# A change to a kernel

A Trainium2 kernel in Tile. Each change is traced through the code before it is run; then its result is given, and at the end why.

## The inputs

From the reference program:

~~~python
D_MODEL = 2048
BATCH = 1
SEQ = 256
DEPTH = 2
POOL_WINDOWS = (2, 4, 8, 16)
N_POOL_GROUPS = len(POOL_WINDOWS)
POOL_GROUP_DIM = D_MODEL // N_POOL_GROUPS
HEAD_DIM = 128
N_HEADS = D_MODEL // HEAD_DIM
DILATED_BRANCHES = ((128, 1), (512, 4), (2048, 16))
ATTN_BLOCK = 128
D_FF = 128 * ((8 * D_MODEL // 3 + 127) // 128)
CONV_WIDTH = 3
N_A_LAYERS = DEPTH // 2
N_B_LAYERS = DEPTH - N_A_LAYERS
DEEPNORM_ALPHA = (2.0 * DEPTH) ** 0.25
DEEPNORM_BETA = (8.0 * DEPTH) ** -0.25
LN_EPS = 1e-5
NEG_INF = -1e30
kernel_name = "yoco_pool_dilated_attn_convffn_deepnorm"
_drawn_inputs = setup_inputs
def setup_inputs(seed: int = 0) -> dict:
    key = jax.random.key(seed)
    ks = jax.random.split(key, 20)
    f32 = jnp.float32
    D, G, C, F = D_MODEL, N_POOL_GROUPS, POOL_GROUP_DIM, D_FF
    def nrm(k, shape, scale):
        return jax.random.normal(k, shape, f32) * scale
    return {
        "x": nrm(ks[0], (BATCH, SEQ, D), 1.0),
        "pool_w_in": nrm(ks[1], (N_A_LAYERS, D, D), D ** -0.5),
        "pool_w_grp": nrm(ks[2], (N_A_LAYERS, G, C, C), C ** -0.5),
        "pool_scale": 1.0 + nrm(ks[3], (N_A_LAYERS, D), 0.1),
        "pool_w_out": nrm(ks[4], (N_A_LAYERS, D, D), D ** -0.5 * DEEPNORM_BETA),
        "attn_w_q": nrm(ks[5], (N_B_LAYERS, D, D), D ** -0.5),
        "attn_w_o": nrm(ks[6], (N_B_LAYERS, D, D), D ** -0.5 * DEEPNORM_BETA),
        "shared_w_k": nrm(ks[7], (D, D), D ** -0.5),
        "shared_w_v": nrm(ks[8], (D, D), D ** -0.5 * DEEPNORM_BETA),
        "ffn_w_up": nrm(ks[9], (DEPTH, D, 2 * F), D ** -0.5 * DEEPNORM_BETA),
        "ffn_conv_w": nrm(ks[10], (DEPTH, CONV_WIDTH, 2 * F), CONV_WIDTH ** -0.5),
        "ffn_conv_b": nrm(ks[11], (DEPTH, 2 * F), 0.02),
        "ffn_w_down": nrm(ks[12], (DEPTH, F, D), F ** -0.5 * DEEPNORM_BETA),
        "ln1_g": 1.0 + nrm(ks[13], (DEPTH, D), 0.02),
        "ln1_b": nrm(ks[14], (DEPTH, D), 0.02),
        "ln2_g": 1.0 + nrm(ks[15], (DEPTH, D), 0.02),
        "ln2_b": nrm(ks[16], (DEPTH, D), 0.02),
    }
def setup_inputs(seed=0):
    import zlib
    import numpy as np
    out = dict(_drawn_inputs(seed))
    spreads = {}
    factors = {'ffn_conv_b': 8.0}
    for name, (base, spread) in spreads.items():
        noise = np.random.default_rng([zlib.crc32(name.encode()), seed]).standard_normal(out[name].shape)
        drawn = base * np.exp(spread * noise) if base else spread * noise
        out[name] = __import__('jax').numpy.asarray(drawn.astype(out[name].dtype))
    for name, factor in factors.items():
        out[name] = (out[name] * factor).astype(out[name].dtype)
    return out
~~~

## The kernel

This version passes the check below. Parts that the changes do not touch are left out, as marked.

~~~python
import math
from contextlib import ExitStack
import concourse.bass as bass
import concourse.tile as tile
from concourse import mybir
from concourse._compat import with_exitstack
from concourse.masks import make_identity
F32 = mybir.dt.float32
F32R = mybir.dt.float32r
I32 = mybir.dt.int32
AF = mybir.ActivationFunctionType
OP = mybir.AluOpType
AX = mybir.AxisListType
D = 2048
T = 256
P = 128
NQ = 4
FF = 5504
NF = FF // P
ALPHA = 4.0 ** 0.25
EPS = 1e-5
SP_AHEAD = 3
WARM = 5
WARM2 = 2
LD_AHEAD = 5
NEG = -1e30
@with_exitstack
def trunk(ctx: ExitStack, tc: tile.TileContext, x, pool_w_in, pool_w_grp, pool_scale, pool_w_out,
# ... lines 29 to 31 left out
    V, A, PE = nc.vector, nc.scalar, nc.tensor
    ctx.enter_context(tc.manual_schedule())
    const = ctx.enter_context(tc.tile_pool(name="const", bufs=1))
    rawp = ctx.enter_context(tc.tile_pool(name="rawp", bufs=3))
    wp = ctx.enter_context(tc.tile_pool(name="wp", bufs=SP_AHEAD + 1))
    xcp = ctx.enter_context(tc.tile_pool(name="xcp", bufs=7))
    hp = ctx.enter_context(tc.tile_pool(name="hp", bufs=5))
    lnp = ctx.enter_context(tc.tile_pool(name="lnp", bufs=1))
    psp = ctx.enter_context(tc.tile_pool(name="psp", bufs=8, space=bass.MemoryType.PSUM))
    def bank(nm):
        return psp.tile([P, 512], F32, name=nm, tag="ps")
    units = []
    state = {"loaded": 0, "split": 0, "done": 0}
    raw, wh, wl = {}, {}, {}
    pending, before = [], {}
    def pieces(i, nk):
        return [slice(k, k + 1) for k in range(nk)] if i < 4 else [slice(0, nk)]
    def do_load(i, part=None):
        src = units[i][0]
        if src is None:
            return
        nk, n = src.shape[0] // P, src.shape[1]
        if not part:
            raw[i] = rawp.tile([P, nk, n], F32, name=f"raw{i}", tag="raw")
        rows = src.rearrange("(k p) n -> p k n", p=P)
        ks = pieces(i, nk)
        for s in ks if part is None else ks[1:] if part else ks[:1]:
            nc.sync.dma_start(raw[i][:, s], rows[:, s])
    def do_split(i):
        if len(units[i]) > 3:
            return split_sums(i, units[i][3])
        r = raw.pop(i)
        shape = [P, r.shape[1], r.shape[2]]
        wh[i] = wp.tile(shape, F32R, name=f"wh{i}", tag="wh")
        wl[i] = wp.tile(shape, F32R, name=f"wl{i}", tag="wl")
        for j, s in enumerate(pieces(i, r.shape[1])):
            A.copy(wh[i][:, s], r[:, s])
            V.tensor_tensor(wl[i][:, s], r[:, s], wh[i][:, s].bitcast(F32), OP.subtract)
            if i == 0 and j == 0:
                x_quad(0, (1,))
    B1, B2, N1, N2 = slice(0, 2), slice(2, 4), slice(0, 256), slice(256, 512)
    def split_sums(i, kind):
        h = wh[i] = wp.tile([P, 4, 512], F32R, name=f"wh{i}", tag="wh")
        l = wl[i] = wp.tile([P, 4, 512], F32R, name=f"wl{i}", tag="wl")
# ... lines 76 to 92 left out
    def ahead(i):
        while state["loaded"] < min(len(units), i + LD_AHEAD + 1):
            do_load(state["loaded"])
            state["loaded"] += 1
        n = max(0, min(i - 1, SP_AHEAD) if i > 2 else 0)
        while state["split"] < min(len(units), i + n + 1):
            do_split(state["split"])
            state["split"] += 1
    def later(n, fn):
        if n == 0:
            fn()
        else:
            pending.append([n, fn])
    def run_units(upto):
        while state["done"] < upto:
# ... lines 108 to 118 left out
            for p in ready:
                p[1]()
            if post is not None:
                post()
            state["done"] += 1
    XW = T + 2
    def mm_quad(xq, ps, first, last, mode, mid, shifted):
        def go(h, l):
# ... lines 127 to 135 left out
            for i, (k, m) in enumerate(order):
                c = slice(m * P, (m + 1) * P)
                st, sp = first and k == 0, last and k == nk - 1
                if mode == "ab":
                    PE.matmul(ps[m], h[:, k, c], q[:, k, :, :T], start=st, stop=False)
                    PE.matmul(ps[m][:, :T], l[:, k, c], q[:, k, 0, :T], start=False, stop=sp and not shifted)
                else:
                    PE.matmul(ps[m][:, :n], h[:, k, c], q[:, k, 0, :n], start=st, stop=False)
                    PE.matmul(ps[m][:, :n], h[:, k, c], q[:, k, 1, :n], start=False, stop=False)
                    PE.matmul(ps[m][:, :n], l[:, k, c], q[:, k, 0, :n], start=False, stop=sp and not shifted)
                if sp and shifted:
                    PE.matmul(ps[m][:, :T], neg1, ST["cs"], start=False, stop=True)
                if mid is not None and i == 7:
                    mid()
        return go
    def group(w, r0s, c0, ncol, xqs, post, mode="ab", mids=(), shifted=False):
        ps = []
        for j, (r0, nr) in enumerate(r0s):
            last = j == len(r0s) - 1
            units.append((w[r0:r0 + nr, c0:c0 + ncol],
                          mm_quad(xqs[j], ps, j == 0, last, mode, mids[j] if j < len(mids) else None, shifted),
                          (lambda: post(ps)) if last else None))
    def group_tm(w, r0s, c0, ncol, xqs, post, apart=False, seven=(), early=None):
        ps, held = [], []
        def leave():
            early(*ps[2:4])
        def opened():
            ps.extend([bank("t0"), bank("t1")])
            if seven:
                ps.extend([bank("s2"), bank("s3")])
        opening, closing = (min(seven), max(seven)) if seven else (None, None)
        def mk_seven(kind, j):
            fst, fin, op, cl = j == 0, j == len(r0s) - 1, j == opening, j == closing
            def go(h, l):
                if kind == "a" and fst:
                    opened()
                x, sums = xqs[j](), seven[j]()
                def a(k, t):
                    return lambda hl, kk: x[:, k + kk, hl, t * P:t * P + P]
                def sm(i):
                    return lambda hl, kk: sums[i][hl][:, kk, :]
# ... lines 177 to 190 left out
        def go_t(h, l, q, t, j, to=None, c=slice(0, 512)):
            nk = h.shape[1]
            s = slice(t * P, t * P + P)
            to = ps[t] if to is None else to
            for k in range(nk):
                xh, xl = q[:, k, 0, s], q[:, k, 1, s]
                PE.matmul(to, xh, h[:, k, c], start=j == 0 and k == 0, stop=False)
                PE.matmul(to, xh, l[:, k, c], start=False, stop=False)
                PE.matmul(to, xl, h[:, k, c], start=False, stop=j == len(r0s) - 1 and k == nk - 1)
        def mk(j):
            def go(h, l):
# ... lines 202 to 205 left out
                held.append((h, l, xqs[j]()))
                if not apart:
                    for t in range(2):
                        go_t(*held[-1], t, j)
                    return
                go_t(*held[-1], 0, j)
                if j == len(r0s) - 1:
                    post(0, ps[0])
                    for half in range(2):
# ... lines 215 to 219 left out
        def done():
            if not apart:
                post(0, ps[0])
                if len(seven) < len(r0s):
                    post(1, ps[1])
                else:
                    post(1, ps[1], 0)
                for y, z in ST.pop("onto", ()):
                    nc.gpsimd.dma_start(y, z, accum_op=OP.add)
        for j, (r0, nr) in enumerate(r0s):
            src = w[r0:r0 + nr, c0:c0 + ncol]
            if j in seven:
                end = None if j < closing else leave if j < len(r0s) - 1 else lambda: (leave(), done())
                units.append((src, mk_seven("a", j), None, "a"))
                units.append((None, mk_seven("b", j), end, "b"))
                continue
            units.append((src, mk(j), done if j == len(r0s) - 1 else None))
    def quad_tile(nm):
        return xcp.tile([P, 4, 2, XW], F32R, name=nm, tag="xc")
    def lo_part(dst, src, n):
        V.tensor_tensor(dst[:, 0:n, 1, :T], src, dst[:, 0:n, 0, :T].bitcast(F32), OP.subtract)
    def split_act(dst, src):
        n = src.shape[1]
        A.copy(dst[:, 0:n, 0, :T], src)
        lo_part(dst, src, n)
    rows4 = [(512 * j, 512) for j in range(4)]
    pools = {}
    H, XC, XP, ST = {}, {}, {}, {}
    vec, cvec, gbx = [], [], {}
    ident = const.tile([P, P], F32, name="ident")
    onesd = const.tile([P, P], F32, name="onesd")
    neg1 = const.tile([P, P], F32R, name="neg1")
    ones4 = const.tile([P, P], F32R, name="ones4")
    epst = const.tile([P, 1], F32, name="epst")
    inv = const.tile([P, 1, 16], F32, name="inv")
    cnt = const.tile([P, 3, P], F32, name="cnt")
    negm = const.tile([P, 3, P], F32, name="negm")
    xsrcs = [lambda j=j: XC[j] for j in range(4)]
    psrcs = [lambda j=j: XP[j] for j in range(4)]
    def resid_last(c, first, lay, which, after):
        def post(ps):
            for m in range(4):
# ... lines 262 to 270 left out
            if c == 0:
                s = fold(H[0], None, "S0", F32R)
                later(1, lambda: shift(s, first, lay, which))
            elif c < 3:
                n = 3 if c == 1 and not first else 1
                later(n, lambda: stats(c))
                later(n + 1, lambda: xp(c, lay, which))
            else:
                folds(3)
                xp(3, lay, which)
                later(1, lambda: chain(ps[0], lay, which, after))
        return post
    def square(q, m):
        if m == 0:
            ST["sq"] = lnp.tile([P, 4, T], F32, name="sq", tag="sq")
        A.activation(ST["sq"][:, m:m + 2], H[q][:, m:m + 2], AF.Square)
    def fold(src, acc, nm, dt=F32):
        t2 = lnp.tile([P, 2, T], F32, name="fold2", tag="fold2")
        V.tensor_tensor(t2, src[:, 0:2, :], src[:, 2:4, :], OP.add)
        t1 = lnp.tile([P, T], dt, name=nm, tag=nm if acc is None and dt == F32 else "f1")
        V.tensor_tensor(t1, t2[:, 0, :], t2[:, 1, :], OP.add)
        if acc is None:
            return t1
        V.tensor_tensor(acc, acc, t1, OP.add)
        return acc
    def folds(q):
        ST["S"] = fold(H[q], ST["S"], "S")
        ST["Q"] = fold(ST["sq"], ST["Q"], "Q")
    def stats(q):
        square(q, 0)
        square(q, 2)
        folds(q)
    def shift(s, first, lay, which):
        ps = bank("shift")
        PE.matmul(ps[:, :T], ones4, s, start=True, stop=True)
        cs = lnp.tile([P, T], F32R, name="cs", tag="cs")
# ... lines 307 to 310 left out
        def one():
            V.tensor_tensor(H[0], H[0], cb, OP.subtract)
            if first:
                pre(1)
            stats(0)
        def two():
            xp(0, lay, which)
            if first:
                pre(2)
                pre(3)
        def pre(q):
            V.scalar_tensor_tensor(H[q], H[q], ALPHA, cb, op0=OP.mult, op1=OP.subtract)
        later(1, one)
        later(2, two)
    def xp(q, lay, which):
        g0 = 32 * which
        XP[q] = t = quad_tile("xp")
        for m in range(4):
            g = vec[lay][:, g0 + 4 * q + m:g0 + 4 * q + m + 1]
            A.activation(t[:, m, 0, :T], H[q][:, m, :], AF.Copy, scale=g)
            V.scalar_tensor_tensor(t[:, m, 1, :T], H[q][:, m, :], g, t[:, m, 0, :T].bitcast(F32),
                                   op0=OP.mult, op1=OP.subtract)
        A.copy(t[:, :, :, T:], gbx[lay, which][:, 4 * q:4 * q + 4].bitcast(F32))
    def chain(ps, lay, which, after):
        PE.matmul(ps[:, :T], onesd, ST["S"], start=True, stop=True)
        PE.matmul(ps[:, T:], onesd, ST["Q"], start=True, stop=True)
        rm = lnp.tile([P, 4, T], F32, name="rm", tag="sq")
# ... lines 338 to 341 left out
        A.activation(var, var, AF.Sqrt, bias=epst)
# ... lines 343 to 346 left out
        def norm(q):
            V.tensor_tensor(H[q], H[q], rb, OP.mult)
            V.tensor_tensor(H[q], H[q], mb, OP.subtract)
        def affine(q):
            XC[q] = quad_tile("xc")
            for m in range(4):
                j = 4 * q + m
                A.activation(H[q][:, m, :], H[q][:, m, :], AF.Identity,
                             scale=vec[lay][:, g0 + j:g0 + j + 1], bias=vec[lay][:, g0 + 16 + j:g0 + 17 + j])
            A.copy(XC[q][:, :, 0, :T], H[q])
        def lo(q):
            lo_part(XC[q], H[q], 4)
            if after is not None:
                later((8, 11, 14, 17)[q], lambda: after(q))
        norm(0)
        for q in range(4):
            if q > 0:
                later(1 + q, lambda q=q: lo(q - 1))
            later(1 + q, lambda q=q: affine(q))
            if q < 3:
                later(1 + q, lambda q=q: norm(q + 1))
        later(5, lambda: lo(3))
    def norm_evac(ps, nb, dst):
        wgb = lnp.tile([P, 4, 2], F32, name="wgb", tag="wgb", bufs=2)
        for m in range(nb):
            A.copy(wgb[:, m, :], ps[m][:, T:XW])
        for m0 in range(0, nb, 2):
            ts = [(m, dst(m)) for m in range(m0, min(nb, m0 + 2))]
            for m, t in ts:
                V.tensor_tensor(t, ps[m][:, :T], ST["rs"], OP.mult)
            for m, t in ts:
                V.scalar_tensor_tensor(t, ST["mr"], wgb[:, m, 0:1], t, op0=OP.mult, op1=OP.subtract)
                A.activation(t, t, AF.Identity, scale=-1.0, bias=wgb[:, m, 1:2])
    def turns(mark, n, nb):
        a, b = units[mark:mark + n], units[mark + n:mark + n + nb]
        units[mark:mark + n + nb] = a[:n - 1] + b[:1] + a[n - 1:] + b[1:]
    def add_last(w, rows, srcs, first, lay, which, after=None):
        for c in range(4):
            group(w, rows, 512 * c, 512, srcs, resid_last(c, first, lay, which, after),
                  mode="a" if c == 3 else "ab", shifted=c > 0 and not first)
    PADW = 16
    pooled_q, mixed_q = {}, {}
    def pool_post(g):
        def post(ps):
            pp = pools["pool"]
            w = 2 << g
            p = pools["pb"][g % 2]
            for m in range(4):
                A.copy(p[:, m, PADW:], ps[m][:, :T])
                if g < 3:
                    V.tensor_tensor(p[:, m, PADW:], p[:, m, PADW:], ps[m][:, T:], OP.add)
            cur, lo, sh = p, 0, 1
            while sh < w:
                nxt = pp.tile([P, 4, PADW + T], F32, name="sw", tag="sw", bufs=2)
                V.tensor_tensor(nxt[:, :, lo + sh:], cur[:, :, lo + sh:], cur[:, :, lo:PADW + T - sh], OP.add)
                cur, lo, sh = nxt, lo + sh, 2 * sh
            po = pp.tile([P, 4, PADW + T], F32, name="po", tag="sw", bufs=2)[:, :, :T]
            n = w - 1
            e = pp.tile([P, 4, 16], F32, name="edge", tag="edge", bufs=2)
            V.tensor_tensor(e[:, :, :n], cur[:, :, PADW:PADW + n], inv[:, :, :n].to_broadcast([P, 4, n]), OP.mult)
            V.tensor_tensor(po[:, :, :n], e[:, :, :n], p[:, :, PADW:PADW + n], OP.subtract)
            V.scalar_tensor_tensor(po[:, :, n:], cur[:, :, PADW + n:], 1.0 / w, p[:, :, PADW + n:],
                                   op0=OP.mult, op1=OP.subtract)
            def two():
                pooled_q[g] = quad_tile("pooled")
                split_act(pooled_q[g], po)
            later(1, two)
        return post
    def grp_post(g):
        def post(ps):
            mixed_q[g] = t = quad_tile("mixed")
            for m in range(4):
                sc = vec[0][:, 64 + 4 * g + m:65 + 4 * g + m]
                A.activation(t[:, m, 0, :T], ps[m][:, :T], AF.Copy, scale=sc)
                V.scalar_tensor_tensor(t[:, m, 1, :T], ps[m][:, :T], sc, t[:, m, 0, :T].bitcast(F32),
                                       op0=OP.mult, op1=OP.subtract)
        return post
    XIN = {}
    def x_quad(q, halves=(0, 1)):
        xin = XIN
        if halves[0] == 0:
            H[q] = hp.tile([P, 4, T], F32, name="h", tag="h")
            XC[q] = quad_tile("xc")
        for half in halves:
            ps = bank("xT")
            for kk in range(2):
                for t in range(2):
                    k = 2 * half + kk
                    PE.transpose(ps[:, kk * T + t * P:kk * T + t * P + P], xin[q, t][:, k * P:(k + 1) * P], ident)
            pv2 = ps.rearrange("p (k t) -> p k t", k=2)
            s = slice(2 * half, 2 * half + 2)
            A.copy(XC[q][:, s, 0, :T], pv2)
            V.tensor_tensor(XC[q][:, s, 1, :T], pv2, XC[q][:, s, 0, :T].bitcast(F32), OP.subtract)
            before.setdefault(min(q + 1, 3), []).append(lambda s=s, pv2=pv2: A.copy(H[q][:, s, :], pv2))
    def add_in(g, mids=()):
        group(pool_w_in[0], rows4, 512 * g, 512, xsrcs, pool_post(g), mode="a" if g == 3 else "ab", mids=mids)
    def add_grp(g):
        group(pool_w_grp[0, g], [(0, 512)], 0, 512, [lambda: pooled_q[g]], grp_post(g), mode="a")
    marks = []
    add_in(3, mids=[lambda q=q: x_quad(q) for q in (1, 2, 3)])
    add_in(2)
    add_grp(3)
    add_in(1)
    add_grp(2)
    add_in(0)
    add_grp(1)
    mark = len(units)
    add_last(pool_w_out[0], [(512 * j, 512) for j in (3, 2, 1, 0)], [lambda j=j: mixed_q[j] for j in (3, 2, 1, 0)],
             True, 0, 0, after=lambda q: to_tokens(q))
    outs = units[mark:]
    del units[mark:]
    units.extend(outs[:2])
    add_grp(0)
    units.extend([outs[2], outs[4], outs[3]] + outs[5:])
    marks.append(len(units))
    def ffn(lay):
        w_up, w_dn = ffn_w_up[lay], ffn_w_down[lay]
        gq, gates, xs = {}, {}, {}
        chunks = [(0, 3), (3, 6), (6, 8), (8, 11)]
        every = (0, 1, 2, 3)
        sevens = {q: every for q in range(8)}
        sevens[0] = sevens[3] = (2, 3)
        sets = {0: "C", 1: "A", 2: "B", 3: "C", 4: "A", 5: "B", 6: "A", 7: "B", 9: "A"}
        if lay == 1:
            sevens[9] = (0, 2)
        else:
            del sevens[7]
        free, done, own_at = {}, {}, {}
        def pads():
            u = pools["ffn"].tile([P, 4, 2 + T], F32, name="u", tag="t4")
            V.memset(u[:, :, 0:2], 0.0)
            return u
        def evac(ps, nb, mode):
            u = pads()
            if mode == "x":
                norm_evac(ps, nb, lambda m: u[:, m, 2:])
                return u
            for m in range(nb):
                A.copy(u[:, m, 2:], ps[m][:, T:])
                V.tensor_tensor(u[:, m, 2:], u[:, m, 2:], ps[m][:, :T], OP.add)
            return u
        def conv(u, blk0, nb, then, quick=False):
            cv = cvec[lay]
            c = pools["ffn"].tile([P, 4, T], F32, name="c", tag="t4")
            for m in range(nb):
                j = blk0 + m
                A.activation(c[:, m, :], u[:, m, 2:], AF.Identity, scale=cv[:, 2, j:j + 1], bias=cv[:, 3, j:j + 1])
            def tap(i, to):
                for m in range(nb):
                    j = blk0 + m
                    A.activation(to[:, m, :], u[:, m, i:i + T], AF.Copy, scale=cv[:, i, j:j + 1])
                V.tensor_tensor(c[:, :nb], c[:, :nb], to[:, :nb], OP.add)
            def second():
                tap(1, pools["ffn"].tile([P, 4, T], F32, name="a", tag="t4"))
            def third():
                tap(0, u[:, :, 0:T])
                then(c)
            for n, fn in ((1, second), (2, third)):
                later(0 if quick else n, fn)
        def gate_post(q, nb, mode):
            def post(ps):
                later(2 if mode == "x" else 0, lambda: gate_chain(q, nb, mode, ps))
            return post
        def gate_chain(q, nb, mode, ps):
                u = evac(ps, nb, mode)
                def gated(c):
                    def three():
                        A.activation(c[:, :nb], c[:, :nb], AF.Silu)
                        gates[q] = c
                    later(1, three)
                later(1, lambda: conv(u, 4 * q, nb, gated))
        def left_sums(q, s):
            where = sets[q]
            fp = pools["ffn"]
            pool, tag = {"A": (lnp, "sq"), "B": (hp, "h"), "C": (fp, "xsc")}[where]
            two = pool.tile([P, 2, 2, 2, P], F32R, name="xs01", tag=tag, bufs=1 if where == "C" else None)
            def apart():
                return [lnp.tile([P, 2, P], F32R, name=f"xs3{nm}", tag=nm) for nm in ("S", "Q")]
            if where == "B":
                one = apart()
            else:
                one = fp.tile([P, 2, 2, P], F32R, name="xs2", tag="xs" if where == "A" else "xsd", bufs=1)
                one = [one[:, 0], one[:, 1]]
            if q == 9:
                own = apart()
            else:
                own = [gq[q][:, 0:2, hl, P:T] for hl in range(2)]
            xs[q] = [[two[:, i, hl] for hl in range(2)] for i in range(2)] + [one, own]
            a11, a12, a21, a22 = (s[:, k:k + 2, t * P:t * P + P] for k, t in ((0, 0), (2, 0), (0, 1), (2, 1)))
            f = pools["ffn"].tile([P, 4, 2 + T], F32, name="f", tag="t4")[:, :, :T]
            d = [f[:, i].rearrange("p (k t) -> p k t", k=2) for i in range(4)]
            V.tensor_tensor(d[0], a21, a22, OP.add)
            V.tensor_tensor(d[1], d[0], a11, OP.subtract)
            V.tensor_tensor(d[2], a21, a11, OP.subtract)
            if q not in own_at:
                V.tensor_tensor(d[3], a12, d[1], OP.subtract)
            def rest():
                both = f[:, 0:2].rearrange("p s (k t) -> p s k t", k=2)
                halve([((two[:, :, 0], two[:, :, 1]), both), (one, d[2])] + [(own, d[3])] * (q not in own_at))
            def halve(vs):
                for v, src in vs:
                    A.copy(v[0], src)
                for v, src in vs:
                    V.tensor_tensor(v[1], src, v[0].bitcast(F32), OP.subtract)
            def last():
                f = pools["ffn"].tile([P, 4, 2 + T], F32, name="f", tag="t4")[:, :, :T]
                d = [f[:, i].rearrange("p (k t) -> p k t", k=2) for i in range(2)]
                for hl in range(2):
                    V.tensor_tensor(d[hl], gq[q][:, 2:4, hl, :P].bitcast(F32), two[:, 1, hl].bitcast(F32), OP.subtract)
                V.tensor_tensor(d[0], d[0], d[1], OP.add)
                halve([(own, d[0])])
            later(1, rest)
            if q in own_at:
                at(own_at[q], last)
        def val_post(q, nb, mode):
            def post(ps):
                later(1 if q == 0 else 0, lambda: val_chain(q, nb, mode, ps))
            return post
        def val_chain(q, nb, mode, ps):
            u = evac(ps, nb, mode)
            def valued(c):
                s = gates.pop(q)
                V.tensor_tensor(s[:, :nb], s[:, :nb], c[:, :nb], OP.mult)
                def three():
                    gq[q] = quad_tile("g")
                    split_act(gq[q], s[:, :nb])
                    if q in sevens:
                        left_sums(q, s)
                at(free.get(q, 0), three)
            after(done.get(q, 0) or state["done"] + (0 if q in (2, 5) or (q == 10 and lay == 0) else 1), lambda: conv(u, NF + 4 * q, nb, valued, q == 10))
        def after(u, fn):
            later(max(u - state["done"], 0), fn)
        def at(u, fn):
            later(max(u - state["done"], 1), fn)
        def up(q):
            nb = min(4, NF - 4 * q)
            x0 = q == 0
            mode = "x" if x0 else "ab"
            mark = len(units)
            group(w_up, rows4, 512 * q, nb * P, psrcs if x0 else xsrcs, gate_post(q, nb, mode),
                  mode=mode)
            group(w_up, rows4, FF + 512 * q, nb * P, xsrcs, val_post(q, nb, "ab"))
            us = units[mark:]
            del units[mark:]
            return us[:4], us[4:]
        def weave(us, ks):
            items = []
            for k in ks:
                if len(k) > 3 and k[3] == "b":
                    items[-1].append(k)
                else:
                    items.append([k])
            ends = []
            def put(item):
                units.extend(item)
                ends.append(len(units) - 1)
            for i, u in enumerate(us):
                if len(items) == 2 and i % 2 == 0:
                    put(items[i // 2])
                units.append(u)
                if len(items) > 2 and i > 0:
                    put(items[i - 1])
            return ends
        def down(n, last):
            qs = (7, 6) if n == 2 and lay == 0 else range(*chunks[n])
            rows = [(512 * q, min(512, FF - 512 * q)) for q in qs]
            srcs = [lambda q=q: gq[q] for q in qs]
            groups = []
            mark = len(units)
            for c in range(4):
                sv = {j: (lambda q=q: xs[q]) for j, q in enumerate(qs) if c in sevens.get(q, ())}
                group_tm(w_dn, rows, 512 * c, 512, srcs, tm_post(lay, n, c), apart=last and c == 3,
                         seven=sv, early=early_post(c, not last))
                groups.append(units[mark:])
                del units[mark:]
            return groups
        for q in range(3):
            for us in up(q):
                units.extend(us)
        for n in (0, 1):
            d = down(n, False)
            q = chunks[n + 1][0]
            ends = [weave(us, ks) for us, ks in zip(up(q) + up(q + 1), d)]
            free[q] = done[q + 1] = ends[3][-1]
            own_at[chunks[n][0]] = ends[1][0]
            if n == 0:
                for us in up(q + 2):
                    units.extend(us)
        d = down(2, False)
        for us, ks in zip(up(8) + up(9) + up(10), [()] + d + [()]):
            units.extend(us)
            units.extend(ks)
        free[9] = len(units) - 5
        mark = len(units)
        if lay == 0:
            rows = [(512 * q, min(512, FF - 512 * q)) for q in (8, 9, 10)]
            add_last(w_dn, rows, [lambda q=q: gq[q] for q in (8, 9, 10)], False, 0, 1)
            turns(mark, 3, 3)
        else:
            groups = down(3, True)
            for g in groups:
                units.extend(g)
            turns(mark, len(groups[0]), len(groups[1]))
    HT = {}
    def to_tokens(q):
        if q == 0:
            ST["hb"] = hp.tile([P, 4, T], F32, name="hb", tag="h")
        hb = ST["hb"]
        hf = hb.rearrange("p m t -> p (m t)")
        V.transpose(hf.rearrange("p (t m c) -> p m t c", t=2, m=4), H[q].rearrange("p m (t c) -> p m t c", t=2))
        def to():
            HT[q] = hp.tile([P, 4, T], F32, name="ht", tag="h").rearrange("p a t -> p (a t)").rearrange(
                "p (t c) -> p t c", t=2)
            return HT[q].rearrange("p t c -> p (t c)")
        moves(hf, to)
    def moves(fr, to):
        fr = fr.rearrange("p (k b j) -> p b k j", k=8, b=4)
        dst = []
        def part(i, n):
            if i == 0:
                dst.append(to().rearrange("p (k a j) -> p a k j", k=8, a=4))
            for ab in range(i, i + n):
                a, b = ab // 4, ab % 4
                nc.sync.dma_start(dst[0][32 * b:32 * b + 32, a], fr[32 * a:32 * a + 32, b])
        for k, (i, n) in enumerate(((0, 6), (6, 5), (11, 5))):
            later(k + 1, lambda i=i, n=n: part(i, n))
    def to_features(c):
        hb = hp.tile([P, 4, T], F32, name="hb", tag="h")
        hf = hb.rearrange("p m t -> p (m t)")
        V.transpose(hf.rearrange("p (m t c) -> p t m c", m=4, t=2), HT[c].rearrange("p t (m c) -> p t m c", m=4))
        def to():
            H[c] = hp.tile([P, 4, T], F32, name="h", tag="h")
            return H[c].rearrange("p m t -> p (m t)")
        moves(hf, to)
    def early_post(c, by_dma):
        def post(p16, p75):
            w = lnp.tile([P, 512], F32, name="w", tag="fold2")
            u = lnp.tile([P, 256], F32, name="u3", tag="f1")
# ... lines 685 to 689 left out
            if by_dma:
                u5 = lnp.tile([P, 256], F32, name="u5", tag="cs")
# ... lines 692 to 701 left out
    def tm_post(lay, n, c):
        parts = [slice(0, 256), slice(256, 512)]
        first, last = n == 0, n == 3
        def post(t, ps, half=None):
            y = HT[c][:, t, :]
            if lay == 0 and n == 2 and t == 1:
                later(3, lambda: to_features(c))
            if half is None and first:
# ... lines 710 to 715 left out
            else:
                V.tensor_tensor(y[:, parts[half]], y[:, parts[half]], ps[:, :256], OP.add)
            if not last:
                return
            if c == 0 and t == 0:
                ST["bn"] = lnp.tile([P, 2, 8, 6], F32, name="bn", tag="cs")
            for i in range(2) if half is None else (half,):
                V.bn_stats(ST["bn"][:, t, 2 * c + i, :], y[:, parts[i]])
            if c == 2 and t == 1:
                for nm, w in (("g", ln2_g), ("b", ln2_b)):
                    r = rawp.tile([P, 4, 512], F32, name=nm, tag="raw")
# ... lines 727 to 733 left out
        def store(by, cc, t, c=slice(0, 512)):
            by.dma_start(out[0, t * P:(t + 1) * P, 512 * cc:512 * cc + 512][:, c], HT[cc][:, t, c])
        def early():
            for t in range(2):
                for cc in range(3):
                    z = HT[cc][:, t, :]
                    V.tensor_tensor(z, z, ST["g"][:, cc, :], OP.mult)
        def finish0():
            mv = lnp.tile([P, 6], F32, name="mv", tag="mv", bufs=2)
# ... lines 743 to 749 left out
            w = lnp.tile([P, 2, 512], F32, name="w", tag="sq")
# ... lines 751 to 756 left out
            t = lnp.tile([P, 512], F32, name="w2", tag="fold2")
            V.scalar_tensor_tensor(t, g[2], mv[:, 4:5], b[2], op0=OP.mult, op1=OP.add)
            V.scalar_tensor_tensor(z[2], z[2], mv[:, 3:4], t, op0=OP.mult, op1=OP.add)
            for cc in (2, 0, 1):
                store(nc.sync, cc, 0)
        def finish1():
            mv = lnp.tile([P, 6], F32, name="mv", tag="mv", bufs=2)
            V.bn_aggr(mv[:, 0:2], ST["bn"][:, 1])
            z = [HT[cc][:, 1, :] for cc in range(4)]
            g, b = [ST["g"][:, cc, :] for cc in range(4)], [ST["b"][:, cc, :] for cc in range(4)]
            ps = [bank("gb") for cc in range(3)]
            for cc in range(3):
                PE.matmul(ps[cc], ident, b[cc], start=True, stop=False)
            A.activation(mv[:, 2:3], mv[:, 1:2], AF.Sqrt, bias=epst)
            V.reciprocal(mv[:, 3:4], mv[:, 2:3])
            V.scalar_tensor_tensor(mv[:, 4:5], mv[:, 0:1], -1.0, mv[:, 3:4], op0=OP.mult, op1=OP.mult)
            dg = lnp.tile([P, P], F32, name="dg", tag="f1")
            V.tensor_scalar(dg, ident, mv[:, 4:5], None, op0=OP.mult)
            for cc in range(3):
                PE.matmul(ps[cc], dg, g[cc], start=False, stop=True)
            V.scalar_tensor_tensor(z[3], z[3], mv[:, 0:1], g[3], op0=OP.subtract, op1=OP.mult)
            V.scalar_tensor_tensor(z[3], z[3], mv[:, 3:4], b[3], op0=OP.mult, op1=OP.add)
            store(nc.scalar, 3, 1)
            for cc in range(2):
                V.scalar_tensor_tensor(z[cc], z[cc], mv[:, 3:4], ps[cc], op0=OP.mult, op1=OP.add)
                store((nc.sync, nc.scalar)[cc], cc, 1)
            for by, c in zip((nc.sync, nc.scalar), parts):
                V.scalar_tensor_tensor(z[2][:, c], z[2][:, c], mv[:, 3:4], ps[2][:, c], op0=OP.mult, op1=OP.add)
                store(by, 2, 1, c)
        return post
    ffn(0)
    marks.append(len(units))
    scale = 1.0 / math.sqrt(P)
    qk, pr, oq, pT, vts = {}, {}, {}, {}, {}
    def v_tile(c):
        if c not in vts:
            vts[c] = pools["attn"].tile([P, 2, 512], F32, name="vt", tag="vt")
        return vts[c][:, 0, :], vts[c][:, 1, :]
    def v_post(c):
        def post(t, ps):
            v = v_tile(c)[t]
            if c > 0:
                V.tensor_tensor(v, v, ps, OP.add)
            elif t == 0:
                A.copy(v, ps)
            else:
                V.tensor_copy(v, ps)
            if t == 1 and c == 3:
                later(1, lambda: transposes(c, (0, 1)))
                later(2, lambda: transposes(c, (2, 3)))
                later(2, lambda: outputs(c, (0, 1)))
                later(3, lambda: outputs(c, (2, 3)))
        return post
    def v_early(c):
        def early(p16, p75):
            v0, v1 = v_tile(c)
            left, right = v0[:, :256], v0[:, 256:]
            A.copy(left, p16[:, :256])
            V.tensor_tensor(right, left, p16[:, 256:], OP.add)
            V.tensor_tensor(v1[:, :256], right, p75[:, :256], OP.add)
            V.tensor_tensor(right, right, p75[:, 256:], OP.add)
            V.tensor_tensor(v1[:, 256:], v1[:, :256], p75[:, 256:], OP.add)
        return early
    vsums = {}
    def v_sums(q, then):
        ap = pools["attn"]
        x = H[q]
        a11, a12, a21, a22 = (x[:, k:k + 2, t * P:t * P + P] for k, t in ((0, 0), (2, 0), (0, 1), (2, 1)))
        f = ap.tile([P, 4, T], F32, name="f", tag="k")
        d = [f[:, i].rearrange("p (k t) -> p k t", k=2) for i in range(4)]
        V.tensor_tensor(d[0], a21, a22, OP.add)
        V.tensor_tensor(d[1], d[0], a11, OP.subtract)
        V.tensor_tensor(d[2], a21, a11, OP.subtract)
        V.tensor_tensor(d[3], a12, d[1], OP.subtract)
        def rest():
            if q < 3:
                t = quad_tile("xsum")
                vsums[q] = [[t[:, i, hl, :T].rearrange("p (k t) -> p k t", k=2) for hl in range(2)] for i in range(4)]
                split_act(t, f)
                then()
                return
            w = lnp.tile([P, 2, T], F32R, name="vs0", tag="fold2")
            z = ap.tile([P, 2, T], F32R, name="vs3", tag="vs3")
            vs = [[w[:, 0], w[:, 1]], [z[:, 0], z[:, 1]]]
            for pair in (("S", "Q"), ("cs", "f1")):
                vs.append([lnp.tile([P, T], F32R, name=f"vs{nm}", tag=nm) for nm in pair])
            for i, v in enumerate(vs):
                A.copy(v[0], f[:, i])
            for i, v in enumerate(vs):
                V.tensor_tensor(v[1], f[:, i], v[0].bitcast(F32), OP.subtract)
            vsums[q] = [[u.rearrange("p (k t) -> p k t", k=2) for u in v] for v in vs]
            then()
        later(1, rest)
    def qk_post(nm, hq):
        def post(ps):
            later(2 if hq == 0 and nm == "k" else 0, lambda: evac(ps))
        def evac(ps):
            ap = pools["attn"]
            o = ap.tile([P, 4, T], F32, name=nm, tag=nm)
            qk[nm] = o
            if hq == 0 and nm == "k":
                norm_evac(ps, 4, lambda m: o[:, m, :])
            else:
                for m in range(4):
                    A.copy(o[:, m, :], ps[m][:, T:])
                    V.tensor_tensor(o[:, m, :], o[:, m, :], ps[m][:, :T], OP.add)
            if nm == "q":
                later(2, lambda: scores(hq, range(0, 2)))
                later(3, lambda: scores(hq, range(2, 4)))
                if hq < 3:
                    later(4, lambda: blocks(hq, (0, 1)))
                    later(7, lambda: blocks(hq, (2, 3)))
                    later(8, lambda: outputs(hq, (0, 1)))
                    later(11, lambda: outputs(hq, (2, 3)))
                if hq == 0:
                    later(4, lambda: v_sums(3, lambda: v_sums(1, lambda: v_sums(2, lambda: None))))
        return post
    def scores(hq, ms):
        ap = pools["attn"]
        for m in ms:
            ps = bank("s")
            q, k = qk["q"][:, m, :], qk["k"][:, m, :]
            PE.matmul(ps[:, 0:P], q[:, :P], k[:, :P], start=True, stop=True)
            PE.matmul(ps[:, P:3 * P], q[:, P:], k, start=True, stop=True)
            if m % 2 == 0:
                two = ap.tile([P, 2, 3, P], F32, name="p", tag="p", bufs=2)
            s = two[:, m % 2]
            sf, nf, cf = (t.rearrange("p a b -> p (a b)") for t in (s, negm, cnt))
            V.scalar_tensor_tensor(sf, ps[:, :3 * P], scale, nf, op0=OP.mult, op1=OP.add)
            mx = ap.tile([P, 6], F32, name="mx", tag="mx", bufs=4)
            parts = ((0, slice(0, P)), (1, slice(P, 3 * P)))
            for t, sl in parts:
                V.tensor_reduce(mx[:, t:t + 1], sf[:, sl], AX.X, OP.max)
            V.tensor_scalar(mx[:, 2:4], mx[:, 0:2], -1.0, None, op0=OP.mult)
            for t, sl in parts:
                A.activation(sf[:, sl], sf[:, sl], AF.Exp, bias=mx[:, 2 + t:3 + t])
            pr[hq, m] = (s, mx, two)
        for m in ms:
            s, mx, _ = pr[hq, m]
            sf, cf = (t.rearrange("p a b -> p (a b)") for t in (s, cnt))
            for t, sl in parts:
                V.scalar_tensor_tensor(sf[:, sl], sf[:, sl], 1.0, cf[:, sl], op0=OP.mult, op1=OP.mult,
                                       accum_out=mx[:, 4 + t:5 + t])
            V.reciprocal(mx[:, 0:2], mx[:, 4:6])
            for t, sl in parts:
                V.tensor_scalar(sf[:, sl], sf[:, sl], mx[:, t:t + 1], None, op0=OP.mult)
    def turned(hq, ms):
        pool, tag = (pools["attn"], "pT") if ms[0] == 0 else (lnp, "sq")
        t = pool.tile([P, 2, 3 * P], F32, name="pTs", tag=tag)
        for m in ms:
            pT[hq, m] = t[:, m % 2]
        return t
    def transposes(hq, ms):
        t = turned(hq, ms)
        for m in ms:
            ps = bank("pT")
            s = pr.pop((hq, m))[0]
            for i in range(3):
                PE.transpose(ps[:, i * P:(i + 1) * P], s[:, i, :], ident)
            A.copy(t[:, m % 2], ps[:, :3 * P])
    def blocks(hq, ms):
        two = pr.pop((hq, ms[0]))[2]
        pr.pop((hq, ms[1]))
        b = hp.tile([P, 6 * P], F32, name="pb", tag="h")
        V.transpose(b, two.rearrange("p h s k -> p (h s k)"))
        t = turned(hq, ms)
        to = t.rearrange("p h s -> p (h s)").rearrange("p (k a j) -> p a k j", k=6, a=4)
        fr = b.rearrange("p (k b j) -> p b k j", k=6, b=4)
        def move(rows):
            for i in rows:
                for j in range(4):
                    nc.sync.dma_start(to[32 * j:32 * j + 32, i], fr[32 * i:32 * i + 32, j])
        later(1, lambda: move((0, 1)))
        later(2, lambda: move((2, 3)))
    def outputs(hq, ms):
        if ms[0] == 0:
            oq[hq] = quad_tile("o")
        vt = vts[hq]
        for m in ms:
            hd = slice(m * P, (m + 1) * P)
            ps = bank("o")
            t = pT.pop((hq, m))
            PE.matmul(ps[:, :T], vt[:, 0, hd], t[:, :T], start=True, stop=False)
            PE.matmul(ps[:, P:T], vt[:, 1, hd], t[:, T:], start=False, stop=True)
            A.copy(oq[hq][:, m, 0, :T], ps[:, :T])
            V.tensor_tensor(oq[hq][:, m, 1, :T], ps[:, :T], oq[hq][:, m, 0, :T].bitcast(F32), OP.subtract)
    def v_group(hq):
        js = (0, 1, 2, 3)
        seven = {0: (), 1: (1, 2, 3), 2: (1, 2, 3), 3: (3,)}[hq]
        group_tm(shared_w_v, rows4, 512 * hq, 512, xsrcs, v_post(hq),
                 seven={j: (lambda j=j: vsums[j]) for j in js if j in seven}, early=v_early(hq))
    for hq in range(4):
        x0 = hq == 0
        group(shared_w_k, rows4, 512 * hq, 512, psrcs if x0 else xsrcs, qk_post("k", hq), mode="x" if x0 else "ab")
        if hq in (1, 2):
            v_group(hq)
        group(attn_w_q[0], rows4, 512 * hq, 512, xsrcs, qk_post("q", hq))
        if hq in (0, 3):
            v_group(hq)
    add_last(attn_w_o[0], rows4, [lambda j=j: oq[j] for j in range(4)], True, 1, 0, after=to_tokens)
    marks.append(len(units))
    ffn(1)
    marks.append(len(units))
    with tc.tile_pool(name="start", bufs=1) as stp:
        one1 = stp.tile([P, P], F32, name="one1")
        for q in range(NQ):
            for t in range(2):
                XIN[q, t] = stp.tile([P, 512], F32, name=f"xin{q}{t}")
            halves = [slice(0, 256), slice(256, 512)] if q == 0 else [slice(0, 512)]
            for i, h in enumerate(halves):
                for t in range(2):
                    nc.sync.dma_start(XIN[q, t][:, h], x[0, t * P:(t + 1) * P, 512 * q:512 * q + 512][:, h])
                if q == 0:
                    do_load(0, i)
            if q in (1, 2):
                do_load(q)
            if q < 3:
                state["loaded"] = q + 1
            if q == 0:
# ... lines 976 to 983 left out
        A.activation(ones4, one1, AF.Copy, scale=4.0 / D)
# ... lines 985 to 992 left out
    with tc.tile_pool(name="pool", bufs=1) as pp:
        pools["pool"] = pp
        pools["pb"] = [pp.tile([P, 4, PADW + T], F32, name=f"pb{i}") for i in range(2)]
# ... lines 996 to 998 left out
        for l in range(2):
            n = 80 if l == 0 else 64
            r = pp.tile([80, P], F32, name=f"vrow{l}")
# ... lines 1002 to 1006 left out
            cr = pp.tile([2 * NF, 4, P], F32, name=f"crow{l}")
# ... lines 1008 to 1010 left out
        def late_consts(l):
# ... lines 1012 to 1014 left out
            t = const.tile([P, 80], F32, name=f"vec{l}")
            A.copy(t[:, :n], ps[:, :n])
            vec.append(t)
            for which in ((0, 1) if l == 0 else (0,)):
                gx = const.tile([P, 16, 2, 2], F32R, name=f"gb{l}{which}")
# ... lines 1020 to 1026 left out
            t = const.tile([P, 4, 2 * NF], F32, name=f"cv{l}")
            A.copy(t, ps.rearrange("p (j c) -> p j c", j=4)[:, :, :2 * NF])
            cvec.append(t)
        def masks(i):
            both = lnp.tile([P, 4, T], F32, name="dist", tag="sq")
            dist, fm = (both[:, j, :P] for j in range(2))
            two = lnp.tile([P, 2, T], I32, name="idist", tag="fold2")
# ... lines 1034 to 1053 left out
    with tc.tile_pool(name="ffn0", bufs=4) as fp:
        pools["ffn"] = fp
        run_units(marks[1])
    with tc.tile_pool(name="attn", bufs=1) as ap:
        pools["attn"] = ap
        run_units(marks[2])
    with tc.tile_pool(name="ffn1", bufs=4) as fp:
        pools["ffn"] = fp
        run_units(marks[3])
_INS = ["x", "pool_w_in", "pool_w_grp", "pool_scale", "pool_w_out", "attn_w_q", "attn_w_o", "shared_w_k",
        "shared_w_v", "ffn_w_up", "ffn_conv_w", "ffn_conv_b", "ffn_w_down", "ln1_g", "ln1_b", "ln2_g", "ln2_b"]
_OUTS = [((1, 256, 2048), "float32")]
def kernel(**inputs):
# ... lines 1067 to 1073 left out
    for name in _INS:
        a = _np.ascontiguousarray(inputs[name])
        arrays[f"in_{name}_dram"] = a
        args.append(nc.dram_tensor(f"in_{name}_dram", a.shape, _mybir.dt.from_np(a.dtype), kind="ExternalInput").ap())
    for i, (shape, dtype) in enumerate(_OUTS):
        dt = _mybir.dt.from_np(_np.dtype(dtype))
        args.append(nc.dram_tensor(f"out_{i}_dram", shape, dt, kind="ExternalOutput").ap())
    with _tile.TileContext(nc) as tc:
        trunk(tc, *args)
    r = _run(nc, [arrays], core_ids=[0])
    got = tuple(r.results[0][f"out_{i}_dram"] for i in range(len(_OUTS)))
    return got[0]
~~~

## The check

Each version is built for the chip and then run in the instruction-level simulator with its race detector on. The run must end, and the outputs must be finite and agree with the reference within bounds. A version can fail by a data race, a semaphore race, a deadlock, NaN or inf, wrong values, a read of memory that it has not written, or a refusal by the build. The simulator fills memory that was never written with NaN and refuses most reads of bytes that still belong to an earlier tile. Tile gives a tile its slot at its first write; tiles of one tag take their slots in the order in which the code first writes them, while other ready work may be reordered; a deadlock over slots is found when the kernel is built.

## Change 1, to the kernel above

~~~diff
--- before.py
+++ after.py
@@ -466,11 +466,11 @@
         every = (0, 1, 2, 3)
         sevens = {q: every for q in range(8)}
         sevens[0] = sevens[3] = (2, 3)
-        sets = {0: "C", 1: "A", 2: "B", 3: "C", 4: "A", 5: "B", 6: "A", 7: "B", 9: "A"}
+        sets = {0: "C", 1: "A", 2: "B", 3: "C", 4: "A", 5: "B", 6: "A", 7: "CB"[lay], 9: "A"}
         if lay == 1:
             sevens[9] = (0, 2)
         else:
-            del sevens[7]
+            sevens[7] = (0, 1)
         free, done, own_at = {}, {}, {}
         def pads():
             u = pools["ffn"].tile([P, 4, 2 + T], F32, name="u", tag="t4")
@@ -527,7 +527,7 @@
             else:
                 one = fp.tile([P, 2, 2, P], F32R, name="xs2", tag="xs" if where == "A" else "xsd", bufs=1)
                 one = [one[:, 0], one[:, 1]]
-            if q == 9:
+            if len(sevens[q]) < 4 and q not in own_at:
                 own = apart()
             else:
                 own = [gq[q][:, 0:2, hl, P:T] for hl in range(2)]
@@ -862,12 +862,12 @@
                     V.tensor_tensor(o[:, m, :], o[:, m, :], ps[m][:, :T], OP.add)
             if nm == "q":
                 later(2, lambda: scores(hq, range(0, 2)))
+                if hq < 3:
+                    later(4 - (hq == 1), lambda: blocks(hq, (0, 1)))
+                    later(7 - (hq == 1), lambda: blocks(hq, (2, 3)))
+                    later(10 if hq == 1 else 8, lambda: outputs(hq, (0, 1)))
+                    later(11, lambda: outputs(hq, (2, 3)))
                 later(3, lambda: scores(hq, range(2, 4)))
-                if hq < 3:
-                    later(4, lambda: blocks(hq, (0, 1)))
-                    later(7, lambda: blocks(hq, (2, 3)))
-                    later(8, lambda: outputs(hq, (0, 1)))
-                    later(11, lambda: outputs(hq, (2, 3)))
                 if hq == 0:
                     later(4, lambda: v_sums(3, lambda: v_sums(1, lambda: v_sums(2, lambda: None))))
         return post
~~~

### Trace

1. The hunks in order.
   - `sets[7]` becomes `"CB"[lay]`: layer 0 gets "C" (tags `xsc`, `xsd`), layer 1 keeps "B".
   - In layer 0, `del sevens[7]` becomes `sevens[7] = (0, 1)`. Columns c=0,1 of `down(2)` take the seven-product path for q=7, with `xs[7]`.
   - `if q == 9` becomes `len(sevens[q]) < 4 and q not in own_at`. This chooses `apart()` (lnp tags `S`, `Q`) for `own`.
   - In `qk_post`, the hq<3 registrations move before `scores(2,3)`. For hq=1, blocks come at 3 and 6 and the first outputs at 10.

2. Which q now gets `own = apart()`? The dict `own_at` is filled while `ffn` builds units, before any `left_sums` runs: `own_at[chunks[n][0]]` gives keys 0 and 3.
   - q=0 and 3 have length 2 but are in `own_at`, so they keep the gq slice as before.
   - Layer 1 q=9, length 2, stays apart.
   - Layer 0 q=7 becomes apart. It must, because c=2,3 still multiply `gq[7]` plainly, and the slice form would overwrite `gq[7][:, 0:2, hl, P:T]`.
   - No KeyError: `left_sums` runs only under `if q in sevens`.

3. Are operands written before use? Let E be the last unit of `down(1)`.
   - `done[7]=ends[3][-1]` is E, so q=7's value conv starts there, with `third` at E+2, `three` and `left_sums` at E+3, and `rest` at E+4.
   - The two `up(8)` groups fill E+1..E+8; the first `down(2)` unit is E+9.
   - `rest` fills `two`, `one` and, since 7 is not in `own_at`, `own`. Each `own` tile is [P,2,P], the shape of d[3]. `xs[7]` is bound at E+3, five units before the earliest split that could look ahead to it.

4. Do the slots come free? `xsc` and `xsd` have one buffer each, earlier held by q=3, whose last reader is c=3 of `down(1)`, at or before E.
   - `S` and `Q` were held by q=5's `one` (set "B"), also consumed by E.
   - q=6 is "A" (`sq`, `xs`), which is disjoint.
   - Next, `ST["S"]` and `ST["Q"]` belong to the `add_last` after c=3 of `down(2)`, past the c=1 reads of `xs[7]`.
   - Shapes match q=3's tiles, so the pool does not grow.

5. Could the extra `f` on `t4` (four buffers) deadlock? At E+3 the conv's u, c and a have had their last accesses emitted; `f` sits beside s. Then `rest` ends `f` at E+4. Gate 8's tile is asked for only at E+4 or later, and at most a few live tiles remain, so four buffers hold.

6. Group structure in layer 0: qs=(7,6).
   - For c=0,1, seven={0,1}, opening 0, closing 1, so the end is `(leave(), done())`. `len(seven)` equals 2, so `post(1, ps[1], 0)` adds the left half only.
   - That is consistent with every j being seven. For c=2,3, seven={1}, and the whole of ps[1] is posted.
   - Parts of `mk_seven`, `tm_post`, `early_post` and `split_sums` are left out; the branch taken is chosen by printed lengths.

7. Unit counts: c=0,1 now have four units instead of three. `free[9] = len(units) - 5` counts from the end and still names c=3's last unit.
   - `to_features(c)` starts at done+3 and its last move is at done+6. Consecutive groups finish 8, 7, 7 units apart, so hb's slot is released before the next hb. Set "C" keeps `h` out of this.
   - Raw loads: a `None` source loads nothing, so the third real load before i+5 lies no later than i+2, already split.

8. hq=1, q1 closing at U. `scores(0,1)` runs at U+2 and fills pr[1,0] and pr[1,1]. `blocks(0,1)` at U+3 pops only those, so its place before `scores(2,3)` is harmless; `p` has two buffers.
   - Its moves are at U+4 and U+5; the next pb at U+6 follows the last reader of the one spare `h` slot. The second moves are at U+7 and U+8, before outputs at U+10 and U+11.

9. Does output at U+10 collide? k2 takes U+1..4, and v2 takes U+5..11 (7 units).
   - `oq[1]` needs an xc slot: `vsums[1]` has its last use at U+7, so the later request is safer.
   - `vt` has one buffer: v2 first writes it in its end at U+11, after `for p in ready` has run outputs(2,3).
   - `pT` is next written after U+15. Bank request order stays v2, o, o, q2.

10. No fault follows. The riskiest new access is the write of q=7's `own` in `S`/`Q`, closed by `done[7] = ends[3][-1]`, which puts it after q=5's readers; Tile orders the rest. The forecast is a pass, with left-out bodies as the residual risk.

Verdict before the run: it passes the check (chance of passing: 86 in 100).

### Result

The version passed the check. It also gave the right result on a Trainium2 chip.

## Why change 1 passed

A near version deadlocked:

~~~text
DeadlockException: Deadlock detected!
Tile vt_10889 (needed by I-10890, InstTensorCopy from kernel.py::814) is waiting for a slot of tag 'vt' (without tag= or offset=, a tile's tag is its name) of pool 'attn' (bufs=1); all of that tag's slots are held by vt_10229.
Tile o_11015 (needed by I-11016, InstMatmult from kernel.py::939) is waiting for a slot of tag 'ps' of pool 'psp' (bufs=8); all of that tag's slots are held by acc_10903, acc_10904, acc_10905, acc_10906, s2_10648, s3_10649, t0_10646, t1_10647.
[cut]
~~~

From that version to this one:

~~~diff
--- before.py
+++ after.py
@@ -863,10 +863,10 @@
             if nm == "q":
                 later(2, lambda: scores(hq, range(0, 2)))
+                if hq < 3:
+                    later(4 - (hq == 1), lambda: blocks(hq, (0, 1)))
+                    later(7 - (hq == 1), lambda: blocks(hq, (2, 3)))
+                    later(10 if hq == 1 else 8, lambda: outputs(hq, (0, 1)))
+                    later(11, lambda: outputs(hq, (2, 3)))
                 later(3, lambda: scores(hq, range(2, 4)))
-                if hq < 3:
-                    later(4, lambda: blocks(hq, (0, 1)))
-                    later(7, lambda: blocks(hq, (2, 3)))
-                    later(8 if hq == 1 else 8, lambda: outputs(hq, (0, 1)))
-                    later(14 if hq == 1 else 11, lambda: outputs(hq, (2, 3)))
                 if hq == 0:
                     later(4, lambda: v_sums(3, lambda: v_sums(1, lambda: v_sums(2, lambda: None))))
~~~

The tightest place is the single `vt` slot. `v_tile` takes `pools["attn"]` with `bufs=1` and tag `vt`, so v2's first write must follow the last read of v1 in `outputs(1, (2, 3))`.

In the near version that call is `later(14 if hq == 1 else 11, ...)`. The message shows the cycle: `vt_10889` waits on `vt_10229`, while `o_11015`, a bank from `outputs`, waits for tag `ps`. All eight banks are held by `t0`, `t1`, `s2`, `s3` and four `acc` banks. The first four are likely v2's, whose evacuation needs the new `vt`; the `acc` banks are likely the following q group's. The output that would free the old `vt` is coded behind them and gets no bank.

Here `later(11, lambda: outputs(hq, (2, 3)))` applies to hq=1 too. After q1 come four k2 units and seven v2 units, so it comes due in v2's closing unit, where `for p in ready` precedes `post()`. The old `vt` is therefore read before v2's end first writes the new one. The blocks' one-unit advance is not what keeps the moves ahead of the outputs: with blocks at 4 and 7 the last move would fall at U+9, still before the outputs at U+10 and U+11. The order rule comes from the code; the message confirms the slot cycle. The chip result agrees.

The trace in hindsight. Step 9 decided it: v2 first writes `vt` "after `for p in ready` has run outputs(2,3)". The seven units recount: `seven` for hq=2 is (1, 2, 3), giving 1+2·3.

Step 8 holds: the second blocks run at U+6 and `move` follows one and two units later, and `blocks(0,1)` pops keys that `scores(2,3)` does not touch.

Step 3 is false in "five units before the earliest split that could look ahead to it". With `SP_AHEAD = 3` the printed `ahead` splits unit E+9 at E+6, three units after E+3. This does no harm, because `xs[7]` is fetched by `seven[j]()` only when unit E+9 itself runs.

Steps 4, 6 and 9 lean on left-out lines (`mk_seven`, `tm_post`, `run_units`). Step 5 asserted its `t4` count without a full tally. The run settles those doubts for this version.

To carry over. When delayed callbacks are retimed, count units to each one and check that the last reader of a one-buffer tag is coded before the next tile's first write, and before the PSUM banks it needs are all held by groups that wait on that tag or end only after it.
